# A change to a kernel

A Trainium2 kernel in Tile. Each change is traced through the code before it is run; then its result is given, and at the end why.

## The inputs

From the reference program:

~~~python
D_MODEL = 1024
BATCH = 1
SEQ = 512
DEPTH = 1
MEM_LEN = 256
HEAD_DIM = 64
CHUNK = 128
A_GROUPS = 4
A_WIDTH = D_MODEL // 2
A_GROUP_W = A_WIDTH // A_GROUPS
SWA_HEADS = 4
SWA_KV_HEADS = 2
SWA_WIDTH = SWA_HEADS * HEAD_DIM
SWA_KV_WIDTH = SWA_KV_HEADS * HEAD_DIM
WINDOW = 128
MEM_HEADS = 4
MEM_WIDTH = MEM_HEADS * HEAD_DIM
MIX_WIDTH = A_WIDTH + SWA_WIDTH + MEM_WIDTH
IN_WIDTH = 2 * A_WIDTH + SWA_WIDTH + 2 * SWA_KV_WIDTH + MEM_WIDTH + MIX_WIDTH
N_BUCKETS = 32
MAX_DISTANCE = 128
EPS = 1e-6
NEG = -1e30
CHUNK_2 = 64
Q_BLOCK = 128
N_HEADS = 16
N_KV_HEADS = 4
ROPE_DIM = HEAD_DIM // 4
ROPE_THETA = 500000.0
IDX_HEADS = 8
IDX_DIM = 64
TOPK_MAX = 256
SSD_D_INNER = 2 * D_MODEL
SSD_HEAD_DIM = 64
SSD_HEADS = SSD_D_INNER // SSD_HEAD_DIM
SSD_GROUPS = 4
SSD_STATE = 128
SSD_CONV = 4
SSD_XBC = SSD_D_INNER + 2 * SSD_GROUPS * SSD_STATE
N_EXPERT_GROUPS = 4
EXPERTS_PER_GROUP = 8
EXPERT_TOPK = 2
EXPERT_HIDDEN = 256
Q_W = N_HEADS * HEAD_DIM
IN_PROJ_W = sum(SPLITS)
def setup_inputs(seed=0):
    out = dict(first_inputs(seed))
    for name, value in second_inputs(seed + 1).items():
        if name != "x":
            out[name + "_2"] = value
    return out
def setup_inputs(seed=0):
    import zlib
    import numpy as np
    out = dict(_drawn_inputs(seed))
    spreads = {}
    factors = {'mem_norm_g': 4.134,
     'v_norm_b': 4.674,
     'attn_sinks': 4.891,
     'attn_norm_2': 2.69,
     'q_norm_2': 8.0,
     'k_norm_2': 7.108,
     'idx_k_norm_2': 5.445,
     'conv_b_2': 2.752,
     'ssd_norm_2': 3.827,
     'ffn_norm_2': 2.819,
     'b_route_group_2': 4.547,
     'b_route_expert_2': 5.974,
     'd_skip_2': 2.997}
    for name, (base, spread) in spreads.items():
        noise = np.random.default_rng([zlib.crc32(name.encode()), seed]).standard_normal(out[name].shape)
        drawn = base * np.exp(spread * noise) if base else spread * noise
        out[name] = __import__('jax').numpy.asarray(drawn.astype(out[name].dtype))
    for name, factor in factors.items():
        out[name] = (out[name] * factor).astype(out[name].dtype)
    return out
~~~

## The kernel

This version passes the check below. Parts that the changes do not touch are left out, as marked.

~~~python
from contextlib import ExitStack
from itertools import chain
import numpy as np
import concourse.bass as bass
import concourse.tile as tile
from concourse import mybir
from concourse._compat import with_exitstack
F32 = mybir.dt.float32
F32R = mybir.dt.float32r
BF16 = mybir.dt.bfloat16
I32 = mybir.dt.int32
U32 = mybir.dt.uint32
# ... lines 13 to 16 left out
P = 128
T = 512
NT = 4
# ... lines 20 to 22 left out
def run(gen):
    for _ in gen:
        pass
# ... lines 26 to 34 left out
class Ker:
# ... lines 36 to 46 left out
    def banks(self, mm, aux, acc=1):
# ... lines 48 to 51 left out
        self.ps = self.pss.enter_context(self.tc.tile_pool(name=self.nm("ps"), bufs=2, space=PSUM, reuse_waits="tile"))
    def nm(self, s):
        self.n += 1
        return f"{s}_{self.n}"
    def tb(self, dt=F32):
        t = self.big.tile([P, 1024], dt, tag="tb", name=self.nm("tb"), bufs=self.ntb)
# ... lines 58 to 79 left out
    def pmm(self):
        t = self.ps.tile([P, 512], F32, tag="mm", name=self.nm("pmm"), bufs=self.nb[0])
        return t
    def paux(self):
        self.na4 += 1
        if self.aux4 and self.na4 % 4 == 0:
            return self.pacc()
        return self.ps.tile([P, 512], F32, tag="aux", name=self.nm("paux"), bufs=self.nb[1])
    def pacc(self):
        t = self.ps.tile([P, 512], F32, tag="acc", name=self.nm("pacc"), bufs=self.nb[2])
# ... lines 90 to 99 left out
        on = self.const.tile([P, 2], BF16, name="on16")
# ... lines 101 to 111 left out
        self.ident = self.cst[:, 0:128]
# ... lines 113 to 115 left out
        self.iota1 = self.cst[:, 385:449]
# ... lines 117 to 122 left out
    def rows(self, name, pool, eng=None):
        src = self.a[name]
# ... lines 125 to 131 left out
    def rv(self, name):
        o, n, first = RV[name]
        return (self.rvt1 if first else self.rvt)[:, o:o + n]
    def wsplit(self, raw, pool_lo=False, dve_hi=False, wp=None, later=None):
        nc = self.nc
        wp, nw, tag = wp or (self.wp, self.nw, "")
        hi = wp.tile([P, 1024], F32R, tag="whi" + tag, name=self.nm("whi"), bufs=nw)
        nc.vector.tensor_copy(hi, raw) if dve_hi else nc.scalar.copy(hi, raw)
        lo = wp.tile([P, 1024], F32R, tag="wlo" + tag, name=self.nm("wlo"), bufs=nw)
# ... lines 141 to 146 left out
    def wload(self, key):
        raw = self.tb()
        src = self.a[key[0]]
# ... lines 150 to 171 left out
    def gemm_t(self, units, xh, xl, kts, done, cols=2, n=T):
# ... lines 173 to 176 left out
        for u, ks in zip(units, kts):
            hi, lo = self.wget(*u)
            w = 1024 // len(ks)
            for i, k in enumerate(ks):
                first, last = m == 0, m == nk - 1
# ... lines 182 to 191 left out
    def gemm_t2(self, us, xh, xl, dones):
        nc = self.nc
        ps = [[self.pmm(), self.pmm()] for _ in us]
        for j in range(2):
            ws = [self.wget(*u[j]) for u in us]
# ... lines 197 to 209 left out
    def gemm_th(self, us, xh, xl, done):
        nc = self.nc
        ps = [[self.pmm(), self.pmm()] for _ in us]
        ws = [[self.wget(*x, hold=True) for x in u] for u in us]
# ... lines 214 to 230 left out
    def gemm_rh(self, us, xh, xl, dones):
        nc = self.nc
        ps = [[self.pmm(), self.pmm()] for _ in us]
        ws = [[self.wget(*u[j], hold=True) for u in us] for j in range(2)]
# ... lines 235 to 251 left out
    def gemm_r2(self, us, xh, xl, dones, before=None):
        nc = self.nc
        ps = [[self.pmm(), self.pmm()] for _ in us]
        for j in range(2):
            ws = [self.wget(*u[j]) for u in us]
# ... lines 257 to 271 left out
    def gemm_r(self, units, xh, xl, done, nt=NT):
# ... lines 273 to 292 left out
        return self.tc.manual_schedule(engines=e | {nc.gpsimd.engine} if pool else e) if self.man else ExitStack()
    def split(self, src, g=None, hi=None, lo=None):
# ... lines 295 to 305 left out
    def rms_col(self, ssq, nt, n, eps=EPS, t0=0):
        nc = self.nc
        pc = self.paux()
# ... lines 309 to 325 left out
    def acc_sq(self, acc, src, first, eng=None):
# ... lines 327 to 391 left out
    def rel_bias(self):
# ... lines 393 to 397 left out
        oh = self.t2()[:nb, :384]
# ... lines 399 to 408 left out
        src = bass.AP(tensor=scr.tensor, offset=scr.offset + 127, ap=[[4 * 384 - 1, P], [384, 4], [1, 256]])
# ... lines 410 to 442 left out
    def block1(self):
# ... lines 444 to 468 left out
            def f(pr):
                for t in range(NT):
                    nc.scalar.activation(av[t][:, g * 256:(g + 1) * 256], pr[t], AF.Copy, scale=rcs[0][:, t:t + 1])
# ... lines 472 to 516 left out
            def f(ps):
                qs = [self.t2() for _ in range(2)]
                for q, p in zip(qs, ps):
                    nc.vector.tensor_tensor(q, p, rb, op=ALU.mult)
                for q in qs:
                    for j in range(2):
                        out.append(self.q_stack(q[j * 64:j * 64 + 64], j))
# ... lines 524 to 547 left out
        nc.gpsimd.tensor_tensor(g4(wtri), g4(wsp), self.tri.unsqueeze(1).to_broadcast([P, 4, P]), op=ALU.mult)
# ... lines 549 to 557 left out
        def logits(u):
# ... lines 559 to 564 left out
            for i in range(2):
# ... lines 566 to 575 left out
                hs = slice(2 * i, 2 * i + 2)
# ... lines 577 to 585 left out
            nm = self.sm([P, 4], "anm")
            nc.vector.tensor_scalar(nm, mx, -1.0, None, op0=ALU.mult)
            st[u] = [L3, wk, mx, nm]
        def expo(u):
            L3, wk, mx, nm = st[u]
# ... lines 591 to 593 left out
            if u[0] == 0:
                es = self.sm([P, 4], "aes")
# ... lines 596 to 642 left out
            def f(ps):
                us = [self.t2() for _ in range(2)]
                for u, p in zip(us, ps):
                    nc.vector.tensor_tensor(u, p, rb, op=ALU.mult)
                ss = []
                for c in range(2):
                    gi = 2 * g + c
                    pm = self.paux()
                    for t in range(NT):
                        nc.tensor.matmul(pm[:, t * P:(t + 1) * P], vc[t][:, gi * P:(gi + 1) * P],
                                         wtri[:, gi * P:(gi + 1) * P], start=True, stop=True)
                    s = self.t2()
                    nc.vector.tensor_tensor(g4(s), g4(pm), bsp[:, gi:gi + 1].to_broadcast([P, 4, P]), op=ALU.add)
                    ss.append(s)
                self.gelu2(us)
                for u, s in zip(us, ss):
                    nc.vector.scalar_tensor_tensor(s, s, 0.5, u, op0=ALU.mult, op1=ALU.mult)
                    ya.append(s)
# ... lines 661 to 663 left out
            def f(ps):
                zs = self.silu_from(ps, rbh)
                for c, z in enumerate(zs):
                    k = 2 * g + c
                    y = ya[k] if k < 4 else (ob if k < 6 else oc)[:, (k % 2) * 512:(k % 2 + 1) * 512]
                    nc.gpsimd.tensor_tensor(z, z, y, op=ALU.mult)
                for z in zs:
                    h, l = self.split(z)
                    yh.append(h)
                    yl.append(l)
            return f
        z = [self.gemm_t(u1(7 + g), hh, hl, KK, z_done(g)) for g in range(4)]
        units = [(0, n) for n in range(NT)] + [(1, n) for n in range(NT)]
# ... lines 677 to 684 left out
        for k in range(8):
            if k % 2 == 0:
                xt = self.tL() if k < 6 else self.t4()
# ... lines 688 to 693 left out
            def f(ps, ts=slice(0, T)):
                for c in range(2):
                    k = 2 * g + c
                    nc.vector.tensor_copy(os_[k][:, ts], ps[c][:, ts])
                    if g == 3 and ts.start == 0:
                        osq.append(self.t2())
                    self.acc_sq(osq[max(k - 5, 0)][:, ts], ps[c][:, ts], k in (0, 6, 7))
# ... lines 701 to 705 left out
        for h, _ in enumerate(self.gemm_th([uo(2), uo(3)], yh, yl, lambda g, p, ts: o_done(2 + g)(p, ts))):
# ... lines 707 to 748 left out
    def block2(self, hh, hl, ssq):
# ... lines 750 to 759 left out
            def f(pr):
                for t in range(NT):
                    nc.scalar.activation(dst(t), pr[t], AF.Copy, scale=r["c"][:, t:t + 1])
# ... lines 763 to 780 left out
            def f(ps):
                t_ = self.t2()
                nc.vector.tensor_tensor(t_, ps[0], rbh, op=ALU.mult)
                nc.scalar.activation(t_, t_, AF.Tanh)
                nc.scalar.dma_start(self.gd[i], t_)
# ... lines 786 to 967 left out
        units = [(kv, c, b) for kv in range(4) for c in range(2) for b in range(NT)]
        pr = prep_all()
# ... lines 970 to 979 left out
    def ssd_prep(self):
        nc, tc = self.nc, self.tc
        dtr = self.misc[:, :, 72:104]
        big = lambda n: self.c2.tile([P, NT, 32], F32, name=n)
# ... lines 984 to 1005 left out
        nw = 24 * 5
# ... lines 1007 to 1020 left out
        pr = self.paux()
# ... lines 1022 to 1056 left out
            def f(ps):
                if i == 0:
                    d["xs"], d["y"] = self.t8(), self.t8()
                self.conv_silu(ps, (4 * g + 2 * i, 4 * g + 2 * i + 1), (d["xs"][:, 2 * i], d["xs"][:, 2 * i + 1]), rb)
                for j in (2 * i, 2 * i + 1):
                    nc.scalar.activation(d["y"][:, j], d["xs"][:, j], AF.Copy, scale=self.pv("d_skip", 4 * g + j))
# ... lines 1063 to 1065 left out
            def f(ps):
                self.silu_from(ps, rbh, d["z"][2 * i:2 * i + 2])
# ... lines 1068 to 1073 left out
    def ssd_chain(self, g, need):
# ... lines 1075 to 1077 left out
        hs = slice(8 * g, 8 * g + 8)
# ... lines 1079 to 1082 left out
        def s0(c):
# ... lines 1084 to 1096 left out
            pc = self.paux()
# ... lines 1098 to 1104 left out
            if c < NT - 1:
                bt = s["bt"] = self.ms([P, P], "bt")
                nc.scalar.copy(bt, pc[:, P:2 * P])
                xe = s["xe"] = self.t2()
# ... lines 1109 to 1120 left out
        def s2(c):
# ... lines 1122 to 1124 left out
            py = self.pacc()
# ... lines 1126 to 1156 left out
        pr = self.bcast_rows(r, NT)
# ... lines 1158 to 1170 left out
            def f(ps):
                for i in range(2):
                    m = self.mB[2 * c + i]
                    if g == 0:
                        nc.scalar.copy(m, ps[i])
                    else:
                        nc.vector.tensor_tensor(m, ps[i], m, op=ALU.add)
                if then:
                    then(c)
# ... lines 1180 to 1208 left out
            def f(ps):
                for t_, p in zip(ma[2 * g:2 * g + 2], ps):
                    nc.vector.scalar_tensor_tensor(t_, t_, 1.0, p, op0=ALU.add, op1=ALU.mult)
# ... lines 1212 to 1222 left out
        for _ in range(4):
# ... lines 1224 to 1239 left out
    def block2c(self, mh, ml):
        nc, a, pool = self.nc, self.a, self.p4
        wr = pool.tile([P, 8, 36], F32, name="wr")
        nc.scalar.dma_start(wr, a["wroute"])
        grow = self.rows("ffn_row", pool)
        for k in range(8):
            nc.gpsimd.tensor_scalar(wr[:, k], wr[:, k], self.pv("ffn_g", k), None, op0=ALU.mult)
        self.hth = [self.tb(F32R) for _ in range(4)]
        self.htl = [self.tb(F32R) for _ in range(4)]
        self.ssq3 = [pool.tile([P, T], F32, name="ssq3")]
# ... lines 1250 to 1255 left out
        def done(g, ps, ts=slice(0, T)):
# ... lines 1257 to 1266 left out
        def logits(g, t0, n, ks=None):
            for k in ks or (2 * g, 2 * g + 1):
                for t in range(t0, t0 + n):
                    nc.tensor.matmul(pl[:, t * 36:(t + 1) * 36], xs[k][:, t * P:(t + 1) * P], wr[:, k],
                                     start=(k == 0 and t == 0), stop=(k == 7), skip_group_check=True)
        def rows(g, t0, n):
            for k in (2 * g, 2 * g + 1):
# ... lines 1274 to 1276 left out
                nc.scalar.copy(self.acc[:, t0:t0 + n, ks], v(pt))
                hf = self.t2()[:, :n * P]
                nc.vector.tensor_tensor(v(hf), v(pt), grow[:, ks].unsqueeze(1).to_broadcast([P, n, P]), op=ALU.mult)
                c = k % 2 * 512 + t0 * P
                c = slice(c, c + n * P)
                nc.scalar.copy(self.hth[k // 2][:, c], hf)
# ... lines 1283 to 1285 left out
        run(self.gemm_t2([uo(0), uo(1)], mh, ml, [lambda ps: done(0, ps), lambda ps: done(1, ps)]))
# ... lines 1287 to 1295 left out
                rows(2, ts.start // P, 2)
        last = []
        self.route_start()
        gt = self.gemm_th([uo(2), uo(3)], mh, ml, half)
        next(gt)
# ... lines 1301 to 1306 stand in the diff
        ts = slice(256, 512)
        pc = self.rms_sum(self.ssq3[:1], 2, False)
        with self.norm1(True):
            done(3, last, ts)
            hf = self.hf()
            v = lambda x: x.rearrange("p (t d) -> p t d", t=2)
            pts, hs, cs = {}, {}, {}
            for k in (6, 7):
                pts[k] = self.tpose([xs[k][:, t * P:(t + 1) * P] for t in (2, 3)])[:, :256]
                hs[k] = hf[:, k % 2 * 256:k % 2 * 256 + 256]
                cs[k] = slice(k % 2 * 512 + 256, k % 2 * 512 + 512)
                nc.vector.tensor_tensor(v(hs[k]), v(pts[k]), grow[:, k * P:(k + 1) * P].unsqueeze(1).to_broadcast([P, 2, P]),
# ... lines 1319 to 1321 left out
            self.rms_sum(self.ssq3[1:], 2, True, pc)
            logits(3, 2, 2, (7,))
            r = self.route(1, pc)
            next(r)
            for k in (6, 7):
                nc.scalar.copy(self.hth[3][:, cs[k]], hs[k])
                nc.gpsimd.tensor_tensor(self.htl[3][:, cs[k]], hs[k], self.hth[3][:, cs[k]], op=ALU.subtract)
            for k in (6, 7):
                nc.scalar.copy(self.acc[:, 2:4, k * P:(k + 1) * P], v(pts[k]))
            run(r)
            self.route_end()
    def route_start(self):
        pool = self.pa
        tl = lambda n, w, dt=F32: pool.tile([P, NT, w], dt, name=n)
        kp = lambda n, w: self.pa.tile([P, NT, w], F32, name=n)
        self.r = dict(lg=kp("lg", 36), gm=kp("gm", 1), v8=kp("v8", 8), ei=kp("ei", 2), oh=[kp("oh0", 32), kp("oh1", 32)],
                      eq=tl("eq", 4), gi=tl("gi", 1), em=tl("em", 32), i8=tl("i8", 8, U32), mb=tl("mb", 32, BF16),
                      mx=pool.tile([P, 2], F32, name="mx"))
    def rms_sum(self, ssq, t0, last=True, pc=None):
        first = pc is None
        if first:
            pc = self.paux()
        for i, s in enumerate(ssq):
            for t in range(2):
                self.nc.tensor.matmul(pc[:, t:t + 1], s[:, (t0 + t) * P:(t0 + t + 1) * P], self.ones[:, 0:1],
                                      start=(first and i == 0 and t == 0), stop=(last and i == len(ssq) - 1), skip_group_check=True)
        return pc
    def hf(self):
        return self.p4.tile([P, T], F32, tag="hf", name=self.nm("hf"), bufs=1)
    def route(self, h, pc):
# ... lines 1352 to 1354 left out
        lg, gm, v8, ei, eq, gi, em, i8, mb = (self.r[n][:, ts] for n in ("lg", "gm", "v8", "ei", "eq", "gi", "em", "i8", "mb"))
        oh = [o[:, ts] for o in self.r["oh"]]
        c = self.sm([P, 4], "rc")
        nc.vector.tensor_scalar(c[:, :2], pc[:, :2], 1.0 / 1024, EPS, op0=ALU.mult, op1=ALU.add)
# ... lines 1359 to 1366 left out
        nc.vector.tensor_tensor(eq, gl, gm.to_broadcast([P, 2, 4]), op=ALU.is_equal)
        nc.vector.scalar_tensor_tensor(eq, eq, -64.0, iota[:, 0:4].unsqueeze(1).to_broadcast([P, 2, 4]), op0=ALU.mult, op1=ALU.add)
        nc.vector.tensor_reduce(gi, eq, axis=AX.X, op=ALU.min)
        nc.vector.tensor_tensor(eq, eq, gi.to_broadcast([P, 2, 4]), op=ALU.not_equal)
# ... lines 1371 to 1380 left out
        nc.vector.tensor_tensor(mb, oh[0], oh[1], op=ALU.add)
# ... lines 1382 to 1391 left out
        nc.vector.tensor_tensor(self.posm[:, ts], pp[:, :64].rearrange("p (t e) -> p t e", t=2), mb, op=ALU.mult)
        nc.vector.tensor_reduce(self.r["mx"][:, h:h + 1], pp[:, 64:96], axis=AX.X, op=ALU.max)
        r8 = rc[:, :2].unsqueeze(2).to_broadcast([P, 2, 8])
        for i in (4, 5):
            w6 = self.wc[:, ts].rearrange("p t j (b e) -> p t j b e", e=6)[:, :, :, :, i]
            nc.gpsimd.tensor_copy(w6[:, :, 0], r8)
            nc.gpsimd.tensor_tensor(w6[:, :, 1], r8, w6[:, :, 0], op=ALU.subtract)
    def route_end(self):
# ... lines 1400 to 1403 left out
        pt = self.paux()
        for t in range(NT):
            nc.tensor.transpose(pt[:32, t * P:(t + 1) * P], self.posm[:, t], self.ident)
        nc.vector.tensor_copy(self.posT, pt[:32])
    def route_rest(self):
# ... lines 1409 to 1413 left out
        nc.vector.tensor_tensor(ge, r["lg"][:, :, 0:4], r["gm"].to_broadcast([P, NT, 4]), op=ALU.subtract)
# ... lines 1415 to 1425 left out
        tmp, tm2 = (pool.tile([P, 256], F32, tag="th", name=self.nm("th"), bufs=2)[:, :P].rearrange("p (t e) -> p t e", e=32)
                    for _ in range(2))
        wc = self.wc
        for j, o in enumerate((tmp, tm2)):
            nc.vector.tensor_tensor(o, r["oh"][j], w[:, :, j:j + 1].to_broadcast([P, NT, 32]), op=ALU.mult)
        nc.vector.tensor_tensor(tmp, tmp, tm2, op=ALU.add)
        w4 = wc.rearrange("p t j (b e) -> p t j b e", e=6)[:, :, :, :, 0:4]
# ... lines 1433 to 1437 left out
    def route_slots(self):
# ... lines 1439 to 1441 left out
        tmp = self.px.tile([P, 256], F32, tag="th", name=self.nm("th"), bufs=2)[:, :P].rearrange("p (t e) -> p t e", e=32)
        sl = tl("sl", 2)
        for j in range(2):
            nc.vector.tensor_tensor(tmp, r["oh"][j], self.posm, op=ALU.mult)
            nc.vector.tensor_reduce(sl[:, :, j], tmp, axis=AX.X, op=ALU.add)
        kp = lambda n, dt=F32: self.px.tile([P, NT, 2], dt, name=n)
        self.row1, self.has1 = kp("row1", I32), kp("has1")
# ... lines 1449 to 1455 stand in the diff
        nc.vector.tensor_scalar(sl[:, 0:2], sl[:, 0:2], -1.0, 1.0, op0=ALU.mult, op1=ALU.add)
        nc.vector.tensor_scalar(sl[:, 2:4], sl[:, 2:4], 64.0, None, op0=ALU.subtract)
        sf = tl("sf", 2)
        nc.vector.tensor_scalar(sf, sl, 1.0, 1.0, op0=ALU.max, op1=ALU.subtract)
        nc.vector.tensor_scalar(sf[:, 0:2], sf[:, 0:2], -1.0, 223.0, op0=ALU.mult, op1=ALU.add)
        nc.vector.tensor_scalar(sf[:, 2:4], sf[:, 2:4], 224.0, None, op0=ALU.add)
# ... lines 1462 to 1482 stand in the diff
        w = self.pg.tile([P, 4, 4], F32, tag="wcol", name=self.nm("wcol"), bufs=2)
        for i in range(8):
            q, e = divmod(i, 4)
            for h in range(2):
                o = i % 2 * 64 + h * 32
                nc.gpsimd.tensor_copy(w[o:o + 32, i // 2, 0:2], wrow[e * 32:e * 32 + 32, 2 * h + q, e:5:4 - e])
        nc.vector.tensor_scalar(w[:, :, 2], w[:, :, 1], 0.5, None, op0=ALU.mult)
        nc.vector.tensor_tensor(w[:, :, 3], w[:, :, 2], w[:, :, 0], op=ALU.mult)
        for i in range(4):
            self.wcol[4 * b + i] = w[:, i, 1:2], w[:, i, 2:3], w[:, i, 3:4]
        yield
    def slots_t(self, p):
        nc = self.nc
        sel = self.pg.tile([32, P], F32R, tag="sel2", name=self.nm("sel2"), bufs=2)
        nc.gpsimd.tensor_copy(sel.rearrange("p (e s) -> p e s", e=2),
# ... lines 1498 to 1508 stand in the diff
            for d in range(8):
                if h == 0:
                    self.xtile(xe)
# ... lines 1512 to 1518 stand in the diff
                yield
    def gather(self, oh, n, xe):
        nc = self.nc
        w = n * 32
        for d in range(8):
            self.xtile(xe)
            pg = self.paux()
            for t in range(NT):
# ... lines 1527 to 1533 stand in the diff
            yield 1
    def gate_up(self, pg, ws, xe, e, i):
        nc = self.nc
        for j in range(2):
            d = 2 * i + j
            for h, w in enumerate(ws):
                nc.tensor.matmul(pg[h * 64:h * 64 + 64], xe[d][:, e + h], w[:, j * 512:(j + 1) * 512], start=(d == 0), stop=(d == 7))
    def act_t(self, pg, r, rh, n=P):
        nc = self.nc
        th = self.pg.tile([P, 256], F32, tag="th", name=self.nm("th"), bufs=2)[:n]
        nc.scalar.activation(th, pg[:n, :256], AF.Tanh, scale=rh[:n])
        nc.vector.scalar_tensor_tensor(th, th, 1.0, pg[:n, :256], op0=ALU.add, op1=ALU.mult)
        nc.vector.scalar_tensor_tensor(th, pg[:n, 256:], r[:n], th, op0=ALU.mult, op1=ALU.mult)
        yield
        pt = self.paux()
        for k in range(2):
            nc.tensor.transpose(pt[:, k * n:(k + 1) * n], th[:, k * P:(k + 1) * P], self.ident[:n, :n])
        ac = self.pg.tile([P, 2, P], F32, tag="ac", name=self.nm("ac"), bufs=2)
        nc.scalar.copy(ac[:, :, :n], pt[:, :2 * n].rearrange("p (k s) -> p k s", k=2))
        yield ac
    def down(self, py, ws, ac, k):
        nc = self.nc
        for q in range(2):
            for h, w in enumerate(ws):
                nc.tensor.matmul(py[q][h * 64:h * 64 + 64], ac[:, k, h * 64:h * 64 + 64], w[:, q * 512:(q + 1) * 512],
                                 start=(k == 0), stop=(k == 1))
    def ytile(self, dt=F32):
        return self.pg.tile([P, 1024], dt, tag="y", name=self.nm("y"), bufs=self.ny)
    def y_store(self, p, py):
        nc = self.nc
        w = self.wcol[p][2]
        y = self.ytile()
        nc.scalar.activation(y[:, :512], py[0], AF.Copy, scale=w)
        nc.vector.tensor_scalar(y[:, 512:], py[1], w, None, op0=ALU.mult)
        nc.scalar.dma_start(self.y1d[p * P:(p + 1) * P], y)
    def y_fetch(self, t):
# ... lines 1570 to 1588 stand in the diff
        self.ys[p] = list(zip(hs, ls))
    def finish(self):
        nc = self.nc
        pos = {}
        def mm(q, t, ps, first, last):
            po = pos[q, t]
# ... lines 1595 to 1618 stand in the diff
            s = slice(q * 512, (q + 1) * 512)
            for t in range(NT):
                po = self.paux()
                ys = [(self.ohT[p], y) for p in ps for y in self.ys[p][q]]
                for n, (o, y) in enumerate(ys):
                    nc.tensor.matmul(po, o[:, t * P:(t + 1) * P], y, start=(n == 0), stop=(n == len(ys) - 1))
                a = self.acc[:, t, s]
                nc.vector.tensor_tensor(a, po, a, op=ALU.add)
                yield 1
    def mraw(self, src, i=0):
        if i < self.nraw:
            t = self.tb()
        elif i < self.nraw + 2 * self.nw:
            t = self.wp.tile([P, 1024], F32, tag=("whi", "wlo")[i % 2], name=self.nm("wr"), bufs=self.nw)
        else:
            t = self.pr.tile([P, 1024], F32, tag="rx", name=self.nm("rx"), bufs=self.nrx)
        self.nc.sync.dma_start(t, src)
        return t
    def moe_start(self):
        self.units = []
        for p in range(17):
# ... lines 1640 to 1724 stand in the diff
        sh = lambda shape, n: self.pg.tile(shape, F32, tag=n, name=self.nm(n), bufs=1)
        with tc.If(cnt > 32):
            ec = self.const.tile([P, 1], F32, name="ec")
            wb = self.const.tile([P, 1], F32, name="wb")
            nc.vector.memset(ec, 0.0)
            with tc.For_i(0, 32, 1) as e:
                nc.vector.memset(wb, 32.0)
                with tc.For_i(1, 8, 1) as w:
                    sel = sh([P, 32], "sel")
                    nc.vector.tensor_scalar(sel, self.iota[:, :32], ec, None, op0=ALU.is_equal)
                    pe, me = sh([P, NT], "pe"), sh([P, NT], "me")
                    t3 = self.pg.tile([P, 256], F32, tag="th", name=self.nm("th"), bufs=2)[:, :P].rearrange("p (t e) -> p t e", e=32)
                    sb = sel.unsqueeze(1).to_broadcast([P, NT, 32])
                    nc.vector.tensor_tensor(t3, self.posm, sb, op=ALU.mult)
                    nc.vector.tensor_reduce(pe, t3, axis=AX.X, op=ALU.add)
                    nc.vector.tensor_tensor(t3, self.r["oh"][0], self.r["oh"][1], op=ALU.add)
                    nc.vector.tensor_tensor(t3, t3, sb, op=ALU.mult)
# ... lines 1742 to 1751 stand in the diff
                    run(self.gather(oh, 1, xe))
                    we = a["we"][bass.ds(e, 1)].rearrange("e i p n -> (e i) p n")
# ... lines 1754 to 1760 stand in the diff
                        nc.vector.tensor_reduce(rs[i * 32:i * 32 + 32], pc[:32, i * 4:i * 4 + 4].rearrange("p (j e) -> p e j", j=2),
                                                axis=AX.X, op=ALU.add)
                    rh = sh([P, 2], "rh")
                    nc.vector.tensor_scalar(rh[:64], rs[:64], 0.5, None, op0=ALU.mult)
                    pg = self.pmm()
                    for i in range(4):
                        self.gate_up(pg, [self.mraw(we[i])], xe, 0, i)
                    *_, ac = self.act_t(pg, rs[:, 0:1], rh[:, 0:1], 64)
                    py = [self.pmm() for _ in range(2)]
                    for i in range(2):
                        self.down(py, [self.mraw(we[4 + i])], ac, i)
                    o = self.pg.tile([P, 1024], F32, tag="y", name=self.nm("yo"), bufs=self.ny)
                    o = o[:, :512], o[:, 512:]
                    for q in range(2):
                        nc.scalar.activation(o[q][:64], py[q][:64], AF.Copy, scale=rh[:64, 0:1])
# ... lines 1776 to 1781 left out
            for t in range(NT):
                x = self.acc[:, t]
                for j in range(2):
                    y = self.pr.tile([P, 1024], F32, tag="rx", name=self.nm("rx"), bufs=self.nrx)
# ... lines 1786 to 1789 left out
PV, RV = {}, {}
def host(inp):
    f = lambda n: np.ascontiguousarray(np.asarray(inp[n]))
    A = {}
    tt = lambda m: np.ascontiguousarray(m.T.reshape(8, P, -1).transpose(1, 0, 2))
    A["xT"] = tt(f("x")[0])
    A["memT"] = tt(f("mem")[0])
    def units(w, kk=4, cols=256):
# ... lines 1798 to 1802 left out
    A["w1"] = units(np.concatenate([av, sk, sv, sq, mq, au, z], axis=1))
    A["wm"] = units(f("w_mem_kv")[0])
    A["wo1"] = units(f("w_out")[0])
# ... lines 1806 to 1815 left out
    A["w2"] = units(np.concatenate(cols, axis=1))
    A["wg"] = units(np.concatenate([ga, gb], axis=1), 8, P)
    A["wab"] = units(f("w_attn_branch_2")[0])
    A["wsb"] = units(f("w_ssd_branch_2")[0])
    A["wo2"] = units(f("w_out_2")[0])
    wr = np.concatenate([f("w_route_group_2")[0], f("w_route_expert_2")[0]], axis=1)
    A["ffn_row"] = f("ffn_norm_2")
    A["wroute"] = np.ascontiguousarray(wr.reshape(8, P, 36).transpose(1, 0, 2))
    we = np.empty((32, 6, P, 1024), np.float32)
# ... lines 1825 to 1829 left out
    we[:, 4:] = f("w_down_2")[0].reshape(32, 2, P, 1024)
    A["we"] = we
    m = np.concatenate([ik, iw, dt, np.zeros((1024, 24), np.float32)], axis=1)
    A["w2m"] = units(m, 8, P)[0]
    inv = (np.float32(500000.0) ** (-np.arange(8, dtype=np.float32) * np.float32(2.0) / np.float32(16))).astype(np.float32)
    ang = (np.arange(T, dtype=np.float32)[:, None] * inv[None, :]).astype(np.float64)
# ... lines 1836 to 1843 left out
    ok = (dist >= 0) & (dist < 128)
    A["bmask"] = np.where(ok, 0.0, NEG)[None, :].astype(np.float32)
    A["onehot"] = ((b[None, :] == np.arange(32)[:, None]) & ok).astype(np.float32)
# ... lines 1847 to 1851 left out
    def addp(name, v):
        nonlocal off
        PV[name] = off
        m = np.ascontiguousarray(v.reshape(-1, P).T)
# ... lines 1856 to 1868 left out
    def addr(name, v, first=False):
        v = v.reshape(1, -1)
        RV[name] = (sum(r.shape[1] for r in rv[first]), v.shape[1], first)
        rv[first].append(v)
# ... lines 1873 to 1884 left out
    return A
@with_exitstack
def tile_kernel(ctx, tc, aps, out, seq=None):
    k = Ker(ctx, tc, aps, seq)
    k.setup()
# ... lines 1890 to 1900 stand in the diff
    with pool("p1", "right") as k.px:
        k.nt2, k.nt4, k.nL = 32, 2, 3
        st = k.block1()
    with ExitStack() as c2, ExitStack() as cb:
        k.c2 = c2.enter_context(pool("c2", "left"))
# ... lines 1906 to 1909 left out
        k.mB = [pb.tile([P, T], F32, name=f"mB{i}") for i in range(8)]
        k.mm = [pb.tile([P, T], F32, name=f"mm{i}") for i in range(8)]
        with pool("p3", "right") as k.px:
# ... lines 1913 to 1919 left out
            k.pa = ctx.enter_context(pool("pa", "left"))
            k.pr = ctx.enter_context(pool("pr", "left"))
            k.acc = k.pa.tile([P, NT, 1024], F32, name="acc")
            for n, dt in (("wts2", F32), ("slot2", I32)):
                setattr(k, n, k.pa.tile([P, NT, 2], dt, name=n))
            k.posm = k.pa.tile([P, NT, 32], F32, name="posm")
            k.wc = k.pa.tile([P, NT, 2, 48], F32R, name="wc")
            k.posT = k.pa.tile([32, T], F32R, name="posT")
            k.maxc = k.pa.tile([P, 1], I32, name="maxc")
# ... lines 1929 to 1931 left out
    with pool("p5", "right") as k.pg:
        k.px = k.pg
# ... lines 1934 to 1937 left out
def build(arrays, seq=None):
# ... lines 1939 to 1942 left out
    out = nc.dram_tensor("out_0_dram", (T, 1024), F32, kind="ExternalOutput").ap()
# ... lines 1944 to 1946 left out
def kernel(**inputs):
    from concourse.bass_utils import run_bass_kernel_spmd as _run
    arrays = host(inputs)
    _, seq = build(arrays)
    nc, _ = build(arrays, seq)
    r = _run(nc, [{f"in_{n}_dram": v for n, v in arrays.items()}], core_ids=[0])
    return r.results[0]["out_0_dram"].reshape(1, T, 1024)
~~~

## The check

Each version is built for the chip and then run in the instruction-level simulator with its race detector on. The run must end, and the outputs must be finite and agree with the reference within bounds. A version can fail by a data race, a semaphore race, a deadlock, NaN or inf, wrong values, a read of memory that it has not written, or a refusal by the build. The simulator fills memory that was never written with NaN and refuses most reads of bytes that still belong to an earlier tile. Tile gives a tile its slot at its first write; tiles of one tag take their slots in the order in which the code first writes them, while other ready work may be reordered; a deadlock over slots is found when the kernel is built.

## Change 1, to the kernel above

~~~diff
--- before.py
+++ after.py
@@ -1301,6 +1301,7 @@
         logits(3, 0, 2)
         for _ in self.route(0, self.rms_sum(self.ssq3, 0)):
             pass
+        self.oh0 = self.oh_half(0, 0)
         rows(3, 0, 2)
         run(gt)
         self.moe_start()
@@ -1449,7 +1450,7 @@
         rw, ok = tl("rw", 2), self.has1
         nc.vector.tensor_scalar(ok, sl, 1.0, None, op0=ALU.is_ge)
         nc.vector.scalar_tensor_tensor(ok, sl, 64.0, ok, op0=ALU.is_le, op1=ALU.mult)
-        nc.vector.scalar_tensor_tensor(ok, r["ei"], 24.0, ok, op0=ALU.is_lt, op1=ALU.mult)
+        nc.vector.scalar_tensor_tensor(ok, r["ei"], 16.0, ok, op0=ALU.is_lt, op1=ALU.mult)
         nc.vector.scalar_tensor_tensor(rw, r["ei"], 64.0, sl, op0=ALU.mult, op1=ALU.add)
         nc.vector.scalar_tensor_tensor(rw, rw, -1.0, ok, op0=ALU.add, op1=ALU.mult)
         nc.vector.tensor_copy(self.row1, rw)
@@ -1462,21 +1463,24 @@
         nc.vector.scalar_tensor_tensor(sf, r["ei"], 448.0, sf, op0=ALU.mult, op1=ALU.add)
         nc.vector.tensor_copy(self.slot2, sf)
         nc.vector.scalar_tensor_tensor(self.wts2, sl, 1.0, w, op0=ALU.is_ge, op1=ALU.mult)
+    def oh_half(self, b, h):
+        nc = self.nc
+        o = (self.pg if h else self.pa).tile([P, 2, 256], F32R, tag=f"oh{h}", name=self.nm("oh"), bufs=1)
+        i = self.iota1[:, h * 32:h * 32 + 32].unsqueeze(1).to_broadcast([P, 8, 32])
+        for t in range(2):
+            nc.vector.tensor_tensor(o[:, t].rearrange("p (e s) -> p e s", s=32), i,
+                                    self.posm[:, 2 * h + t, 8 * b:8 * b + 8].unsqueeze(2).to_broadcast([P, 8, 32]),
+                                    op=ALU.is_equal)
+        return o
     def prep(self, b):
         nc = self.nc
-        oh = self.pg.tile([P, NT, 256], F32R, tag="oh", name=self.nm("oh"), bufs=1)
-        for t in range(NT):
-            i = self.iota1[:, t // 2 * 32:t // 2 * 32 + 32]
-            nc.vector.tensor_tensor(oh[:, t].rearrange("p (e s) -> p e s", s=32),
-                                    i.unsqueeze(1).to_broadcast([P, 8, 32]),
-                                    self.posm[:, t, 8 * b:8 * b + 8].unsqueeze(2).to_broadcast([P, 8, 32]),
-                                    op=ALU.is_equal)
+        oh = self.oh_half(b, 0) if b else self.oh0, self.oh_half(b, 1)
         yield oh
         pc = self.paux()
         for q in range(2):
             for t in range(NT):
                 o = 12 * (t // 2 * 2 + q)
-                nc.tensor.matmul(pc[:, o:o + 12], oh[:, t, q * P:(q + 1) * P], self.wc[:, t, :, 12 * b + 6 * q:12 * b + 6 * q + 6],
+                nc.tensor.matmul(pc[:, o:o + 12], oh[t // 2][:, t % 2, q * P:(q + 1) * P], self.wc[:, t, :, 12 * b + 6 * q:12 * b + 6 * q + 6],
                                  start=(t % 2 == 0), stop=(t % 2 == 1))
         wrow = self.pg.tile([P, 4, 6], F32, tag="wrow", name=self.nm("wrow"), bufs=1)
         nc.vector.tensor_reduce(wrow, pc[:, :48].rearrange("p (q j e) -> p q e j", q=4, j=2), axis=AX.X, op=ALU.add)
@@ -1498,11 +1502,15 @@
                               self.ident[:32, 2 * p:2 * p + 2].unsqueeze(2).to_broadcast([32, 2, 64]))
         pt = self.paux()
         nc.tensor.matmul(pt, sel, self.posT, start=True, stop=True)
-        o = self.pg.tile([P, T], F32R, tag="ohT", name=self.nm("ohT"), bufs=self.no)
+        if p % 2 == 0:
+            self.oht = self.pg.tile([P, 2 * T], F32R, tag="ohT", name=self.nm("ohT"), bufs=self.no)
+        o = self.oht[:, p % 2 * T:p % 2 * T + T]
         nc.vector.tensor_scalar(o, pt, self.iotac, None, op0=ALU.is_equal)
         self.ohT[p] = o
     def xtile(self, xe):
-        xe.append(self.pg.tile([P, 8, 64], F32, tag="xe", name=self.nm("xe"), bufs=self.nxe))
+        if len(xe) % 2 == 0:
+            self.xt = self.pg.tile([P, 2, 8, 64], F32, tag="xe", name=self.nm("xe"), bufs=self.nxe)
+        xe.append(self.xt[:, len(xe) % 2])
     def gather_h(self, oh, xe):
         nc = self.nc
         for h in range(2):
@@ -1512,7 +1520,7 @@
                 pg = (self.pmm if d % 2 else self.paux)()[:, :256]
                 for t in (2 * h, 2 * h + 1):
                     for j, src in enumerate((self.hth, self.htl)):
-                        nc.tensor.matmul(pg, src[d // 2][:, d % 2 * 512 + t * P:d % 2 * 512 + (t + 1) * P], oh[:, t],
+                        nc.tensor.matmul(pg, src[d // 2][:, d % 2 * 512 + t * P:d % 2 * 512 + (t + 1) * P], oh[h][:, t % 2],
                                          start=(t % 2 == 0 and j == 0), stop=(t % 2 == 1 and j == 1))
                 (nc.vector.tensor_copy if h and d % 2 else nc.scalar.copy)(
                     xe[d][:, :, h * 32:h * 32 + 32], pg.rearrange("p (e s) -> p e s", s=32))
@@ -1527,7 +1535,7 @@
                 h = t // 2 * w
                 for j, src in enumerate((self.hth, self.htl)):
                     nc.tensor.matmul(pg[:, h:h + w], src[d // 2][:, d % 2 * 512 + t * P:d % 2 * 512 + (t + 1) * P],
-                                     oh[:, t, :w], start=(t % 2 == 0 and j == 0), stop=(t % 2 == 1 and j == 1))
+                                     oh[t // 2][:, t % 2, :w], start=(t % 2 == 0 and j == 0), stop=(t % 2 == 1 and j == 1))
             (nc.scalar.copy if d % 2 else nc.vector.tensor_copy)(
                 xe[d][:, :n].rearrange("p e (h s) -> p h e s", h=2),
                 pg[:, :2 * w].rearrange("p (h e s) -> p h e s", h=2, s=32))
@@ -1570,19 +1578,15 @@
         nc = self.nc
         x = self.acc[:, t]
         for j in range(2):
-            y = self.ytile()
+            y = self.yf[t % 2 * 2 + j]
             nc.gpsimd.indirect_dma_start(out=y, out_offset=None, in_=self.y1d, in_offset=bass.IndirectOffsetOnAxis(
                 ap=self.row1[:, t, j:j + 1], axis=0))
             nc.vector.scalar_tensor_tensor(x, y, self.has1[:, t, j:j + 1], x, op0=ALU.mult, op1=ALU.add)
     def y_split(self, p, py):
         nc = self.nc
         w = self.wcol[p][2]
-        if p < 14:
-            q4 = [self.pg.tile([P, 512], F32R, tag="xe", name=self.nm("yq"), bufs=self.nxe) for _ in range(4)]
-            hs, ls = q4[:2], q4[2:]
-        else:
-            h, l = self.ytile(F32R), self.ytile(F32R)
-            hs, ls = ([x[:, :512], x[:, 512:]] for x in (h, l))
+        h, l = self.ytile(F32R), self.ytile(F32R)
+        hs, ls = ([x[:, :512], x[:, 512:]] for x in (h, l))
         for q in range(2):
             nc.scalar.activation(hs[q], py[q], AF.Copy, scale=w)
             nc.vector.scalar_tensor_tensor(ls[q], py[q], w, hs[q], op0=ALU.mult, op1=ALU.subtract)
@@ -1595,24 +1599,32 @@
             ys = [(self.ohT[p], y) for p in ps for y in self.ys[p][q]]
             for n, (o, y) in enumerate(ys):
                 nc.tensor.matmul(po, o[:, t * P:(t + 1) * P], y, start=(first and n == 0), stop=(last and n == len(ys) - 1))
-        fold = self.fold
-        for q in range(2):
-            for t in range(NT):
-                pos[q, t] = self.pmm() if q else self.paux()
-                if (q, t) in fold:
-                    nc.tensor.matmul(pos[q, t], self.ident, self.acc[:, t, q * 512:(q + 1) * 512], start=True, stop=False)
-                mm(q, t, (14,), (q, t) not in fold, False)
-                yield 1
-        for q in range(2):
+        def early(q, t):
+            pos[q, t] = self.pmm() if q else self.paux()
+            if (q, t) in self.fold:
+                nc.tensor.matmul(pos[q, t], self.ident, self.acc[:, t, q * 512:(q + 1) * 512], start=True, stop=False)
+            mm(q, t, (14,), (q, t) not in self.fold, False)
+        def late(q, t):
             s = slice(q * 512, (q + 1) * 512)
-            for t in range(NT):
-                mm(q, t, (15,), False, True)
-                a = self.acc[:, t, s]
-                if (q, t) in fold:
-                    nc.scalar.copy(a, pos[q, t])
-                else:
-                    nc.vector.tensor_tensor(a, pos[q, t], a, op=ALU.add)
-                nc.sync.dma_start(self.out[t][:, s], a)
+            mm(q, t, (15,), False, True)
+            a = self.acc[:, t, s]
+            if (q, t) in self.fold:
+                nc.scalar.copy(a, pos[q, t])
+            else:
+                nc.vector.tensor_tensor(a, pos[q, t], a, op=ALU.add)
+            nc.sync.dma_start(self.out[t][:, s], a)
+        for t in range(NT):
+            early(0, t)
+        yield 1
+        for t in (0, 1):
+            early(1, t)
+        for t in range(NT):
+            late(0, t)
+        for t in (0, 1):
+            late(1, t)
+        for t in (2, 3):
+            early(1, t)
+            late(1, t)
     def scatter(self, ps):
         nc = self.nc
         for q in range(2):
@@ -1640,85 +1652,103 @@
             self.units += [(e, j) for j in range(4) for e in (2 * p, 2 * p + 1) if p < 16]
             self.units += [(e, j) for j in (4, 5) for e in (2 * p - 2, 2 * p - 1) if p]
         self.mr, self.mf = {}, 0
-        for _ in range(self.nraw + self.nrx):
+        n, m = self.nraw + self.nrx, 2 * self.nw
+        self.first = [*range(self.nraw), *range(self.nraw + m, n + m), *range(self.nraw, self.nraw + m)]
+        self.extra = [("y", self.ny)] * 3 + [("xe", self.nxe)] * 4 + [("ohT", self.no)] * 2
+        self.at = {}
+        for _ in range(n):
             self.moe_fetch()
     def moe_fetch(self):
-        if self.mf < len(self.units):
-            e, i = self.units[self.mf]
-            n = self.nraw + self.nrx + 2 * self.nw
-            first = self.mf < self.nraw + self.nrx
-            k = self.mf % n
-            k = k if k < self.nraw else k + 2 * self.nw if k < self.nraw + self.nrx else k - self.nrx
-            self.mr[e, i] = self.mraw(self.a["we"][e, i], k)
+        u = self.mf
+        if u < len(self.units):
+            e, i = self.units[u]
+            n, m = len(self.first), len(self.extra)
+            if n <= u < n + m:
+                tag, bufs = self.extra[u - n]
+                t = self.pg.tile([P, 1024], F32, tag=tag, name=self.nm("wr"), bufs=bufs)
+                self.nc.sync.dma_start(t, self.a["we"][e, i])
+            else:
+                t = self.mraw(self.a["we"][e, i], self.first[(u if u < n else u - m) % n])
+            self.mr[e, i] = t
+            self.at[e, i] = n <= u < n + m
             self.mf += 1
     def moe(self):
         self.ohT, self.wcol, self.ys = {}, {}, {}
-        for _ in range(2 * self.nw):
+        with self.tc.manual_schedule(engines={self.nc.tensor.engine}):
+            self.moe_body()
+    def moe_body(self):
+        for _ in range(2 * self.nw + len(self.extra)):
             self.moe_fetch()
         pre = self.prep(0)
         oh = next(pre)
         xe, xn = [], []
-        gg = self.gather_h(oh, xe)
-        run(gg)
+        run(self.gather_h(oh, xe))
         self.route_rest()
-        run(pre)
-        at, ac, py = {}, {}, {}
-        work = []
+        at, py = {}, {}
+        gg = iter(())
         def pair(p, j):
-            ws = [self.mr.pop((2 * p + h, j)) for h in range(2)]
-            for _ in range(2):
-                self.moe_fetch()
+            es = [(2 * p + h, j) for h in range(2)]
+            ws = [self.mr.pop(e) for e in es]
+            for e in es:
+                if not self.at[e]:
+                    self.moe_fetch()
             return ws
-        def some(n):
+        def some(gen, n):
             for _ in range(n):
-                while work and next(work[0], 0) == 0:
-                    work.pop(0)
-                if not work:
-                    break
-        one = lambda f: iter([f() or 1])
+                next(gen, None)
         for p in range(17):
+            g, i = divmod(p, 4)
             if p < 16:
-                g, i = divmod(p, 4)
                 if i == 0 and p:
-                    some(100)
                     xe = xn
                 pg = self.pmm()
                 for j in range(4):
                     self.gate_up(pg, pair(p, j), xe, 2 * i, j)
+                if p == 0:
+                    run(pre)
                 at[p] = self.act_t(pg, *self.wcol[p][:2])
                 next(at[p])
                 if p == 1:
                     self.route_slots()
-                if i == 0 and g < 3:
-                    pre = self.prep(g + 1)
-                    oh = next(pre)
-                elif i == 1 and g < 3:
-                    run(pre)
-                    xn = []
-                    work.append(self.gather(oh, 8, xn))
-                if p == 14:
-                    for k in range(12, 16):
-                        self.slots_t(k)
-                if p == 15:
-                    work.append(self.scatter((12, 13)))
+            if p == 16:
+                fin = self.finish()
+                next(fin)
             if p:
-                ac[p - 1] = next(at.pop(p - 1))
-                some(3 if p < 16 else 100)
-                if p == 16:
-                    work.append(self.finish())
+                if p == 1:
+                    ac = next(at.pop(0))
                 py = [self.pmm() for _ in range(2)]
                 for k in range(2):
-                    self.down(py, pair(p - 1, 4 + k), ac[p - 1], k)
-                    if p == 16:
-                        some(2)
-                if p < 13:
+                    self.down(py, pair(p - 1, 4 + k), ac, k)
+                if p < 9:
                     self.y_store(p - 1, py)
                 else:
                     self.y_split(p - 1, py)
-                if p in (13, 14):
-                    for t in range(2):
-                        self.y_fetch(2 * (p - 13) + t)
-        some(100)
+                if p < 16:
+                    ac = next(at.pop(p))
+            if p == 16:
+                run(fin)
+                break
+            if g < 3:
+                if i == 0:
+                    pre = self.prep(g + 1)
+                    oh = next(pre)
+                elif i == 1:
+                    run(pre)
+                else:
+                    if i == 2:
+                        xn = []
+                        gg = self.gather(oh, 8, xn)
+                    some(gg, 4)
+            if p > 7 and i % 2 == 0:
+                for k in (p, p + 1):
+                    self.slots_t(k)
+            if p > 9:
+                run(self.scatter((p - 2,)))
+            if p == 12:
+                self.yf = [self.pg.tile([P, 1024], F32, tag="xe", name=self.nm("yf"), bufs=self.nxe) for _ in range(4)]
+            if p in (12, 13):
+                for t in range(2):
+                    self.y_fetch(2 * (p - 12) + t)
     def moe_more(self):
         nc, a, tc = self.nc, self.a, self.tc
         cnt = nc.values_load(self.maxc[0:1, 0:1], min_val=0, max_val=T)
@@ -1742,10 +1772,10 @@
                     nc.vector.tensor_reduce(me, t3, axis=AX.X, op=ALU.add)
                     nc.vector.scalar_tensor_tensor(pe[:, 0:2], pe[:, 0:2], wb, me[:, 0:2], op0=ALU.add, op1=ALU.mult)
                     nc.vector.scalar_tensor_tensor(pe[:, 2:4], pe[:, 2:4], wb, me[:, 2:4], op0=ALU.subtract, op1=ALU.mult)
-                    oh = self.pg.tile([P, NT, 256], F32R, tag="oh", name=self.nm("oh"), bufs=1)
+                    oh = [(self.pg if h else self.pa).tile([P, 2, 256], F32R, tag=f"oh{h}", name=self.nm("oh"), bufs=1) for h in range(2)]
                     for h in range(2):
                         nc.vector.tensor_tensor(
-                            oh[:, 2 * h:2 * h + 2, 0:32],
+                            oh[h][:, :, 0:32],
                             self.iota1[:, 32 * h:32 * h + 32].unsqueeze(1).to_broadcast([P, 2, 32]),
                             pe[:, 2 * h:2 * h + 2].unsqueeze(2).to_broadcast([P, 2, 32]), op=ALU.is_equal)
                     xe = []
@@ -1754,7 +1784,7 @@
                     pc = self.paux()
                     for t in range(NT):
                         h = t // 2 * 4
-                        nc.tensor.matmul(pc[:32, h:h + 4], oh[:, t, 0:32], self.wc[:, t, :, 4:6],
+                        nc.tensor.matmul(pc[:32, h:h + 4], oh[t // 2][:, t % 2, 0:32], self.wc[:, t, :, 4:6],
                                          start=(t % 2 == 0), stop=(t % 2 == 1))
                     rs = sh([P, 2], "rs")
                     for i in range(2):
@@ -1890,11 +1920,11 @@
     k.out = out.rearrange("(t p) d -> t p d", p=P)
     pool = lambda n, side: tc.tile_pool(name=n, bufs=1, side=side, reuse_waits="tile")
     k.y2d = tc.dram_tile([32 * 448, 1024], F32, name="scr_y2")
-    k.y1d = tc.dram_tile([24 * 64, 1024], F32, name="scr_y1")
+    k.y1d = tc.dram_tile([16 * 64, 1024], F32, name="scr_y1")
     k.nw, k.nrw, k.n8, k.lo_dve, k.ntb, k.nraw = 4, 3, 4, 2, 13, 5
-    k.fold = [(0, 0)]
+    k.fold = [(0, 3), (1, 1)]
     k.pq = None
-    k.nrx, k.ny, k.nxe, k.no = 5, 5, 16, 4
+    k.nrx, k.ny, k.nxe, k.no = 5, 5, 8, 2
     k.man = True
     k.big = ctx.enter_context(pool("big", "left"))
     k.wp = ctx.enter_context(pool("wp", "left"))
~~~

### Trace

1. Hunks in order.
- `block2c`: `self.oh0 = self.oh_half(0, 0)`, tag `oh0`, pool `pa`.
- `route_slots`: expert bound 24 becomes 16.
- `oh_half`/`prep`: `oh` becomes two [P,2,256] tiles, tags `oh0` (`pa`) and `oh1` (`pg`), bufs 1.
- `slots_t`: one [P,1024] `ohT` tile per two pairs.
- `xtile`: one [P,2,8,64] `xe` tile per two d.
- `gather_h`: index `oh[h][:, t % 2]`; `gather`: index `oh[t // 2][:, t % 2, :w]`.
- `y_fetch`: destination `self.yf[t % 2 * 2 + j]`, tag `xe`.
- `y_split`: always two `y` tiles.
- `finish`: `early`/`late`, PSUM tags `aux`, `mm`.
- `moe_start`/`moe_fetch`: `first`, `extra` (3 `y`, 4 `xe`, 2 `ohT`), `at`.
- `moe_body`: new loop under a manual schedule of TensorE.
- `moe_more`: two `oh` tiles.
- `tile_kernel`: `y1d` 1024 rows, `fold`, `nxe` 8, `no` 2.

2. Is `oh0` read from written bytes? It reads `posm[:, 0:2, 0:8]`, and `route(0, ...)` has run to its end just above, writing `posm[:, ts]`. The line that sets `ts` is left out; `2 * h + t` matches the half split of the old `t // 2`. The tile sits in `pa`, opened on `ctx`, so it lives into p5. `prep(1)` makes the next `oh0` at p=0, after `run(pre)` has emitted the last readers of the first.

3. Weight ring. `first` holds 5+5+8=18 indices, `extra` 9. `moe_start` fetches u=0..9 and `moe_body` 17 more, u=10..26. Unit order: p=0 gate u0-7, p=1 gate u8-15 and down u16-19, p=2 gate u20-27. The extras u18..26 are consumed at p=1 (u18, u19) and p=2 (u20..26), with no refill. The pop of u0 fetches u27 with `first[(27-9)%18]` = `first[0]`, the class of u0. The pop of u27 fetches u45 with `first[36%18]`, again the same class. Lookahead is 27, then 18, so every `pop` finds its key. `pair` emits the fetch before the matmuls, but the old tile's release needs only those matmuls, whose weight operands come from earlier DMAs.

4. Tag `y`, 5 slots. Three extras (u18, u19, u20) leave two. `y_store(0)` at p=1 takes the fourth, after the downs that read u18 and u19. `y_store(1)` at p=2 follows the read of u20. Stores run for pairs 0..7, rows up to 8*128=1024, equal to `16 * 64`, and `ei < 16` gives rows at most 15*64+63=1023. Splits take two tiles each. Pair 8 is split at p=9 and scattered at p=10, after split 9, so four tiles are live. At p=15 split 14 joins pair 13, and `scatter((13,))` frees 13. At p=16 pairs 14 and 15 hold four. The peak of 4 fits in 5.

5. Tag `xe`, 8 slots of 4 KiB. Four extras (u21..24) and four `gather_h` tiles fill all 8. The extras are released by p=2's `gate_up`. The next gather starts at the end of p=2 with `some(gg, 4)` (2 tiles), and p=3 adds 2 more. All eight d are written before `xe = xn` at p=4. Group 0 is last read at p=3 and group 2's gather starts at p=6. At p=12 group 2 is free since p=11, so group 3 plus four `yf` make 8. `yf[0..3]` are first written in creation order at p=12 and rewritten at p=13 after their DVE reads, on the same tile. All eight `y_store` DMAs are emitted by p=8.

6. Tag `ohT`, 2 slots. The extras u25 and u26 are freed at p=2. `slots_t(8), (9)` at p=8 take tile A and (10), (11) at p=10 take tile B. Then (12), (13) at p=12 need a slot. A's last reader is `scatter((9,))` at p=11, emitted earlier. Tile D at p=14 needs B, last read by `scatter((11,))` at p=13. Scatter covers pairs 8..13 and `finish` covers 14 and 15, so with the stored pairs 0..7 each pair is added once.

7. Shapes. `self.xt[:, len(xe) % 2]` is [P,8,64] as before. `o` in `slots_t` is [P,512]. In `gather_h` t is 2h or 2h+1, so `t % 2` is 0 or 1. `wcol[0]` is set by `run(pre)` at p=0 before `act_t`. `prep(g+1)` completes at i=1, before p=4(g+1). `ac` for pair p is made after the downs of p-1, with two slots.

8. PSUM bits. In `prep` the groups of t=0,1 and t=2,3 open and close in sequence within one bank, unchanged in order. The Trainium skill, PSUM — Partial Sum Buffer, says a first matmul clears bits and not data, so closed groups keep their sums. Each `pos` has its own tile. For folded (0,3) and (1,1), the identity matmul starts the group and `mm` gets `first` false. For the others `mm` starts it.

9. Do the `aux` slots suffice at p=16? `early(0, 0..3)` holds four `paux` tiles until `late(0, t)`. The counts `self.nb` and `aux4` are left out. The passing code only suggests them: its `finish` traced four `paux` and four `pmm` tiles before closing any, which would be all 8 banks if they were open at once. So `paux` likely yields four live tiles (4 aux, or 3 aux plus `acc` on every fourth call), and `mm` likely has 4. Between `next(fin)` and `run(fin)`, the new code calls no `paux`, since `ac` for pair 15 was made at p=15 and `if p < 16` skips it. With four consecutive calls, exactly one goes to `acc` under `aux4`. Earlier `aux` tiles (`pt`, scatter's `po`) have readers emitted before.

10. The `mm` tag at p=16. `py` takes 2, and `early(1,0)`, `early(1,1)` take 2 more, making 4 without waiting on `py`. `early(1,2)` needs a slot released by `y_split(15)`, which depends on the downs and on the `y` slots that `scatter((13,))` frees, or by `late(1,0)`; all of these are emitted earlier. In the middle trips `pg` of pair p and `py` make 3, and `pg` is released by the first half of `act_t`. No cycle forms under the fixed TensorE order.

11. Is `acc` complete before the fold reads it? `early(0,3)` and `early(1,1)` read `acc` after `y_fetch` (p=12, 13) and `scatter((13,))` (p=15) in program order, on one tracked tile. `self.ys[14]` exists from p=15 and `self.ys[15]` exists before any `late`.

12. Space. Pool p5: `xe` 16×2 KiB becomes 8×4, `ohT` 4×2 becomes 2×4, `oh` falls from 4 KiB to 2. Pool `pa` grows by 2 KiB, which is neutral during p5 and a growth of 2 KiB while p4 is open. The total cannot be formed from the printed lines.

13. `moe_more`. `oh[h][:, :, 0:32]` is written for both h and read only at `:w` with w=32. `gather(oh, 1, xe)` takes 4 `xe` tiles, all earlier ones being released. The `oh0` tile comes from the outer pool `pa` inside the loop, as `mraw` tiles come from `big`; its bufs of 1 matches the earlier use of the tag. Dtypes are legal: the extras load F32 into F32 from the sync queue, and `yf` is F32 for the indirect DMA on GpSimd.

14. Weighing. No slot count is exceeded, no read precedes its write, and pair coverage is complete. The riskiest access is tile C of `ohT` at p=12 with only two slots, closed by `run(self.scatter((p - 2,)))` at p=11 releasing tile A. The exact fit of eight `xe` slots comes next, closed by `some(gg, 4)` starting only after p=2's `gate_up`. The remaining risks are a slot deadlock under the manual TensorE order and the 2 KiB growth of `pa`. The forecast is a pass.

Verdict before the run: it passes the check (chance of passing: 70 in 100).

### Result

The version deadlocked.

~~~text
DeadlockException: Deadlock detected!
Tile rx_1978_10362 (needed by I-10363, InstDMACopy from kernel.py::1647) is waiting for a slot of tag 'rx' of pool 'pr' (bufs=5); all of that tag's slots are held by rx_1919_10088, rx_1920_10090, rx_1921_10092, rx_1922_10094, rx_1923_10096.
Tile oh_1903_9935 (needed by I-9936, InstTensorTensor from kernel.py::1471) is waiting for a slot of tag 'oh0' of pool 'pa' (bufs=1); all of that tag's slots are held by oh0_9720.
Tile tb_1973_10344 (needed by I-10345, InstDMACopy from kernel.py::1647) is waiting for a slot of tag 'tb' of pool 'big' (bufs=13); all of that tag's slots are held by tb_1829_9504, tb_1830_9505, tb_1831_9506, tb_1832_9507, tb_1833_9508, tb_1834_9509, tb_1835_9510, tb_1836_9511, tb_1914_10078, tb_1915_10080, tb_1916_10082, tb_1917_10084, tb_1918_10086.
Tile wr_1990_10425 (needed by I-10426, InstDMACopy from kernel.py::1647) is waiting for a slot of tag 'wlo' of pool 'wp' (bufs=4); all of that tag's slots are held by wr_1932_10180, wr_1934_10184, wr_1936_10188, wr_1938_10192.
Tile wr_1991_10427 (needed by I-10428, InstDMACopy from kernel.py::1647) is waiting for a slot of tag 'whi' of pool 'wp' (bufs=4); all of that tag's slots are held by wr_1933_10182, wr_1935_10186, wr_1937_10190, wr_1939_10194.
Tile sel2_2221_11394 (needed by I-11395, InstTensorCopy from kernel.py::1501) is waiting for a slot of tag 'sel2' of pool 'p5' (bufs=2); all of that tag's slots are held by sel2_2167_11179, sel2_2170_11185.
Tile oh_1986_10413 (needed by I-10414, InstTensorTensor from kernel.py::1471) is waiting for a slot of tag 'oh1' of pool 'p5' (bufs=1); all of that tag's slots are held by oh_1949_10214.
If the tiles on a line above must be live at the same time, raise bufs= for their tag or give some of them another tag.
  line 1980, in kernel: _, seq = build(arrays)
  line 1974, in build: with tile.TileContext(nc, schedule_with_timeline_sim=True) as tc:
~~~

## Trying a fix

Tile `oh_1903_9935` needs tag `oh0` of pool `pa`, which has one slot, and `oh0_9720` holds it. That holder is not an `oh_half` tile, whose names start with `oh_`. It is the routing mask that `route_start` makes with `kp("oh0", 32)` in `pa`; its name serves as its tag. The change gave `oh_half(0, 0)` the same tag through `tag=f"oh{h}"`. The mask is read later by `route_slots`, and again in `moe_more`, so it cannot be released before the new tile is written. The first gather then never runs, which strands the `tb`, `rx`, `whi`, `wlo`, `sel2` and `oh1` tiles. The one-hot halves need a tag of their own. `moe_more` repeats the slip in its own `oh` allocation and needs the same tag, so that it shares the slots.

~~~diff
--- before.py
+++ after.py
@@ -1466,5 +1466,5 @@
     def oh_half(self, b, h):
         nc = self.nc
-        o = (self.pg if h else self.pa).tile([P, 2, 256], F32R, tag=f"oh{h}", name=self.nm("oh"), bufs=1)
+        o = (self.pg if h else self.pa).tile([P, 2, 256], F32R, tag=f"ohh{h}", name=self.nm("oh"), bufs=1)
         i = self.iota1[:, h * 32:h * 32 + 32].unsqueeze(1).to_broadcast([P, 8, 32])
         for t in range(2):
@@ -1773,5 +1773,5 @@
                     nc.vector.scalar_tensor_tensor(pe[:, 0:2], pe[:, 0:2], wb, me[:, 0:2], op0=ALU.add, op1=ALU.mult)
                     nc.vector.scalar_tensor_tensor(pe[:, 2:4], pe[:, 2:4], wb, me[:, 2:4], op0=ALU.subtract, op1=ALU.mult)
-                    oh = [(self.pg if h else self.pa).tile([P, 2, 256], F32R, tag=f"oh{h}", name=self.nm("oh"), bufs=1) for h in range(2)]
+                    oh = [(self.pg if h else self.pa).tile([P, 2, 256], F32R, tag=f"ohh{h}", name=self.nm("oh"), bufs=1) for h in range(2)]
                     for h in range(2):
                         nc.vector.tensor_tensor(
~~~

With tag `ohh0`, the first half no longer waits for the routing mask, and each later half waits only for matmuls that stand earlier in the TensorE order. The mask and the half now have separate slots, so `pa` needs 512 bytes per partition more than in the failing version. The printed lines do not give the space total. A second deadlock behind this one is possible, but the recounted rings of `y`, `xe` and `ohT` fit. A pass is likely. Chance of passing: 79 in 100.

The patched version passed the check.

The build and check now pass, which bears out the tag clash; it was not run on a chip. The patch cures the fault for the check and gives up 512 bytes per partition of `pa`, no overlap. The `moe_more` hunk was not tested alone. "needs the same tag" is too strong there: another unused tag would do if the pools have the space for it. Tagging the masks apart in `route_start` would mend both places.

## Why change 1 failed

The check states the rule: a tile's first write needs a free slot, and tiles of one tag are first written in code order. In `route_slots`, `tmp` has tag `th`, behind the `th` tiles of `act_t`, which wait for the gather and so for `self.oh0`. That ordering closes the cycle. Before the change, the one-hot tile used tag `oh` in `pg`, where no routing mask could share its slot.

On a chip. The build stops while the instructions are being ordered, so no program exists and nothing reaches a chip.

The trace in hindsight. Step 2 traced the tile's inputs and lifetime, "The tile sits in `pa`, opened on `ctx`, so it lives into p5", and counted only tiles made by `oh_half` as users of the tag. A search of the pool for the string `oh0` would have shown a second live tile on the one slot.

Step 13 repeated the miss with "its bufs of 1 matches the earlier use of the tag", in a loop that reads `self.r["oh"][0]` on every trip. Step 14's "No slot count is exceeded" is therefore false. The counts in steps 3 to 6 hold on recount.

Step 12's "Pool `pa` grows by 2 KiB" rests on the same miss. The slots of a tag are sized to its largest tile, so sharing with the 512-byte mask would add only 1.5 KiB; the full 2 KiB comes with the patched version's separate tag. The trace named no second fault, and its listed risks for `ohT` and `xe` did not come about when the patched version ran the check.

To carry over. When a change adds a tag or moves one to another pool, compare it with every tag and every untagged tile name in that pool, expanding f-strings. On a match, check whether the tag has enough slots for the new tile and every older tile that is still read or written after the new tile's first write.
